# Two-layer conditioned transformer with linear-attention, Fourier and softmax-attention mixer

A Trainium2 kernel in Tile, and a series of changes to it. Each change is traced through the code, then its result is given.

Each layer runs a feed-forward block, a three-branch mixer and a second feed-forward block over a residual `x` kept in SBUF. `Stream` replays a unit order collected in a dry pass: weights arrive by DMA in `raw` tiles, are split, unless their unit is raw, into `hi` and `lo` parts in `c` tiles up to `SUB_AHEAD` parts early, and TensorE adds three matmuls per block in PSUM tiles of the `mm` or `aux` tag. ScalarE and VectorE evacuate PSUM, and with GpSimd they normalise and apply gates. Modulation chunks and the `gla` and `fourier` generators are advanced between yields of the main generator by `run`. Semaphores come from tracked tile dependencies, and every tag hands out its slots in the order of first writes.

## The inputs

The reference program's inputs, by name, type and shape:

~~~text
x: float32 [1, 256, 1024]
c: float32 [1, 1024]
ctx: float32 [1, 256, 1024]
c_ctx: float32 [1024]
w_mod: float32 [2, 1024, 9216]
b_mod: float32 [2, 9216]
norm_pre: float32 [2, 3, 1024]
norm_post: float32 [2, 3, 1024]
ffn_w_gate: float32 [2, 2, 1024, 2816]
ffn_w_up: float32 [2, 2, 1024, 2816]
ffn_w_down: float32 [2, 2, 2816, 1024]
w_in: float32 [2, 1024, 5824]
gla_w_decay: float32 [2, 2, 16, 256]
gla_b_decay: float32 [2, 2, 256]
gla_norm: float32 [2, 128]
mla_q_norm: float32 [2, 384]
mla_w_uq: float32 [2, 384, 768]
mla_kv_norm: float32 [2, 256]
mla_w_ukv: float32 [2, 256, 1024]
w_branch: float32 [2, 3, 512, 1024]
w_out: float32 [2, 1024, 1024]
~~~

## The kernel

This version passes the check below. Parts that the changes do not touch are left out, as marked.

~~~python
from contextlib import ExitStack
import numpy as np
import concourse.bass as bass
import concourse.tile as tile
from concourse import mybir
F32 = mybir.dt.float32
F32R = mybir.dt.float32r
U32 = mybir.dt.uint32
AF = mybir.ActivationFunctionType
ALU = mybir.AluOpType
AX = mybir.AxisListType
PSUM = bass.MemoryType.PSUM
L = 2
D = 1024
NT = 8
FM = 22
M0 = 3
EPS = 1e-6
TAU = 1.0 / 16.0
SM = 96.0 ** -0.5
UNIT = 1024
SUB = 512
RAW_BUFS = 4
C_BUFS = 40
SUB_AHEAD = 7
PER = 4
V_PRE, V_POST, V_BMOD, V_GLAN, V_QN, V_KVN, V_BDEC, NV = 0, 48, 96, 240, 242, 248, 252, 260
C_ID, C_ONE, C_R, C_MASK, C_MH, C_32, NC_ = 0, 128, 256, 384, 544, 548, 549
X_, K_, V_, G_, CKV_, CQ_, FO_, GA_ = 0, 1, 5, 9, 13, 15, 18, 22
ORDER = ((0, 1, 2), (1, 0, 3))
class _Nil:
    def __getattr__(self, _):
        return self
    def __call__(self, *a, **k):
        return self
    def __getitem__(self, _):
        return self
    def __enter__(self):
        return self
    def __exit__(self, *a):
        return False
class Stream:
    def __init__(self, k, order=None):
        self.k, self.order, self.dry = k, order, order is None
        self.seen = []
        self.cur = None
        if self.dry:
            return
        self.subs = []
        self.unit_subs = []
        for u, (key, n, raw) in enumerate(order):
            ids = []
            if raw:
                ids.append(len(self.subs))
                self.subs.append((u, 0, n, True))
            else:
                h = n if n <= SUB else ((n // 128 + 1) // 2) * 128
                for o in range(0, n, h):
                    ids.append(len(self.subs))
                    self.subs.append((u, o, min(h, n - o), False))
            self.unit_subs.append(ids)
        self.dma = 0
        self.raw_t = {}
        self.left = [len(s) for s in self.unit_subs]
        self.done_units = 0
        self.split = 0
        self.parts = {}
        self.u = -1
        self.s = -1
    def _done(self, u):
        self.left[u] -= 1
        if self.left[u] == 0:
            self.raw_t.pop(u)
    def pump(self):
        k, nc = self.k, self.k.nc
        moved = True
        while moved:
            moved = False
            while self.dma < len(self.order) and (self.dma < RAW_BUFS or self.left[self.dma - RAW_BUFS] == 0):
                key, n, _ = self.order[self.dma]
                t = k.raw_p.tile([128, n], F32, tag="raw", name=f"raw{self.dma}")
                nc.sync.dma_start(t, k.src(key))
                self.raw_t[self.dma] = t
                self.dma += 1
                moved = True
            while self.split < len(self.subs):
                u, o, n, raw = self.subs[self.split]
                if raw:
                    self.split += 1
                    moved = True
                    continue
                if self.split > self.s + SUB_AHEAD or u >= self.dma:
                    break
                t = k.c([2, n], f"w{self.split}", F32R)
                hi, lo = t[:, 0, :], t[:, 1, :]
                w = self.raw_t[u][:, o:o + n]
                nc.scalar.copy(hi, w)
                nc.vector.tensor_tensor(lo, w, hi.bitcast(F32), ALU.subtract)
                self.parts[self.split] = (hi, lo, n)
                self._done(u)
                self.split += 1
                moved = True
    def unit(self, key, n, raw=False):
        if self.dry:
            self.seen.append((key, n, raw))
            return _Nil()
        self.u += 1
        assert self.order[self.u] == (key, n, raw), (self.order[self.u], key, n)
        self.cur = None
        if raw:
            self.s += 1
            self.pump()
            return self.raw_t[self.u]
        self.pos = SUB
        self.cur = (None, None, 0)
    def raw_done(self):
        if not self.dry:
            self._done(self.u)
    def next(self, n=128):
        if self.dry:
            return _Nil(), _Nil()
        hi, lo, size = self.cur
        if hi is None or self.pos >= size:
            if self.cur[0] is not None:
                self.parts.pop(self.s)
# ... lines 126 to 128 left out
            self.pos = 0
        p = self.pos
        self.pos += n
        assert self.pos <= size
        return hi[:, p:p + n], lo[:, p:p + n]
class K:
    def __init__(self, nc, tc, io, order=None):
        self.nc, self.tc, self.io = nc, tc, io
        self.dry = order is None
        self.W = Stream(self, order)
    def src(self, key):
        name, idx, a, b = key
        ap = self.io[name][idx]
        return ap if a is None else ap[:, a:b]
    def pools(self, ctx):
        P = lambda **k: ctx.enter_context(self.tc.tile_pool(**k))
        self.const = P(name="const", bufs=1)
        self.raw_p = P(name="raw", bufs=RAW_BUFS)
        self.c_p = P(name="c", bufs=C_BUFS)
        self.s_p = P(name="s", bufs=7)
        self.t_p = P(name="t", bufs=3)
        self.v_p = P(name="v", bufs=6)
        self.mm_p = P(name="mm", bufs=3, space=PSUM)
        self.aux_p = P(name="aux", bufs=5, space=PSUM)
    def c(self, shape, name, dt=F32):
        return self.c_p.tile([128] + list(shape), dt, tag="c", name=name)
    def rows(self, n, name, dt=F32):
        ts = [self.c([min(2, n - j), 512], f"{name}{j}", dt) for j in range(0, n, 2)]
        return [ts[j // 2][:, j % 2, :] for j in range(n)]
    def split_rows(self, n, name):
        return [self.rows(n, name + w, F32R) for w in "hl"]
    def s(self, name, shape=(512,), dt=F32):
        return self.s_p.tile([128] + list(shape), dt, tag="s", name=name)
    def t(self, name, n=256):
        return self.t_p.tile([128, n], F32, tag="t", name=name)
    def v(self, name, n):
        return self.v_p.tile([128, n], F32, tag=f"v{n}", name=name)
    def mm(self, name):
        return self.mm_p.tile([128, 512], F32, tag="mm", name=name)
    def aux(self, name, shape=(512,)):
        return self.aux_p.tile([128] + list(shape), F32, tag="aux", name=name)
    def setup(self):
        nc, c = self.nc, self.const
        self.cond = c.tile([128, NT, 32], F32, name="cond")
        self.cst = c.tile([128, NC_], F32, name="cst")
        self.vec = c.tile([128, NV], F32, name="vec")
        self.wdec = c.tile([48, 2, 256], F32, name="wdec")
        self.x = c.tile([128, NT, 512], F32, name="x")
        for j in range(4):
            nc.sync.dma_start(self.x[:, 2 * j:2 * j + 2, :], self.io["x"][:, 2 * j:2 * j + 2, :])
        nc.scalar.dma_start(self.cond, self.io["cond"])
        nc.scalar.dma_start(self.cst, self.io["cst"])
        nc.scalar.dma_start(self.vec, self.io["vec"])
        nc.scalar.activation(self.cond, self.cond, AF.Silu)
        self.ident = self.cst[:, C_ID:C_ID + 128]
        self.ones = self.cst[:, C_ONE:C_ONE + 128]
        self.modv = [[None] * 9 for _ in range(L)]
    def setup_late(self):
        nc = self.nc
        nc.scalar.dma_start(self.wdec, self.io["wdec"])
        self.gnh = self.const.tile([128, L], F32, name="gnh")
        nc.vector.tensor_scalar(self.gnh, self.vec[:, V_GLAN:V_GLAN + L], 0.5, None, ALU.mult)
        self.cbc = [self.c([1024], f"cbc{r}") for r in range(2)]
        for r in range(2):
            nc.scalar.dma_start(self.cbc[r], self.io["crow"][r:r + 1, :].broadcast_to([128, 1024]))
            nc.scalar.activation(self.cbc[r], self.cbc[r], AF.Silu)
        self.junk = self.c([1024], "junk")
    def mod_finish(self, l, i, m, ts=slice(0, NT)):
        nc = self.nc
        n = ts.stop - ts.start
        o = V_BMOD + (l * 9 + i) * NT
        mt = m[:, ts, :]
        vb = lambda o: self.vec[:, o + ts.start:o + ts.stop].unsqueeze(2).broadcast_to([128, n, 2])
        nc.vector.tensor_tensor(mt, mt, vb(o), ALU.add)
        which, part = divmod(i, 3)
        g = (l * 3 + which) * NT
        if part == 1:
            nc.vector.scalar_tensor_tensor(mt, mt, 1.0, vb(V_PRE + g), ALU.add, ALU.mult)
        elif part == 2:
            nc.vector.scalar_tensor_tensor(mt, mt, 1.0 if which == 1 else 0.5, vb(V_POST + g), ALU.mult, ALU.mult)
    def mod_chunk(self, l, i):
        nc = self.nc
        m = self.const.tile([128, NT, 2], F32, name=f"m{l}_{i}")
        rs = [1] if l == L - 1 and i > 4 else [0, 1]
        if len(rs) == 1:
            nc.vector.memset(m, 0.0)
        for t in range(NT):
            w = self.W.unit(("wmod", (l, i, t), None, None), 1024, raw=True)
            for r in rs:
                nc.vector.scalar_tensor_tensor(w if r else self.junk, w, 1.0, self.cbc[r], ALU.mult, ALU.mult,
                                               accum_out=m[:, t, r:r + 1])
            self.W.raw_done()
            if t < NT - 1:
                yield
        self.mod_finish(l, i, m)
        self.modv[l][i] = m
    def first_mod(self, t, m2):
        nc = self.nc
        ps = self.aux("mod")
        for u in range(2):
            w = self.W.unit(("wm0", (t, u), None, None), 1024, raw=True)
            for k4 in range(4):
                kt = 4 * u + k4
                for g in range(4):
                    o = 256 * k4 + 64 * g
                    nc.tensor.matmul(ps[32 * g:32 * g + 32, 0:64], lhsT=self.cond[:, kt, :], rhs=w[:, o:o + 64],
                                     start=kt == 0, stop=kt == NT - 1)
            self.W.raw_done()
# ... lines 237 to 242 left out
    def start(self):
        nc = self.nc
        self.new_h("h00")
        bc = self.aux("bc0")
        for hf in range(2):
            self.pre_stats(hf, bc[:, 256 * hf:256 * hf + 256])
        m2 = [self.const.tile([128, NT, 2], F32, name=f"m0_{a}") for a in range(2)]
        self.modv[0][0:2] = m2
        pg = [self.mm("pg") for _ in range(M0)]
        pu = [self.aux("pu") for _ in range(M0)]
        for t in range(NT):
            self.first_mod(t, m2)
            for hf in range(2):
                self.pre_tile(0, 0, hf, t, bc[:, 256 * hf:256 * hf + 256])
            self.W.unit(("wgu0", (t,), None, None), M0 * 256)
            for m in range(M0):
                for p in (pg[m], pu[m]):
                    hi, lo = self.W.next()
                    self.acc(p, hi, lo, self.hi[t], self.lo[t], t == 0, t == NT - 1)
            if t == 1:
                self.setup_late()
        return list(zip(pg, pu))
    def rstd(self, sqs, invd, name, bc=None):
        nc = self.nc
        col = self.ones[:, 0:1]
        if len(sqs) == NT:
            gps = self.aux(name + "g")
            for j in range(NT):
                g = 32 * (j % 4)
# ... lines 272 to 274 left out
            sqs, col = [part], self.cst[:, C_32:C_32 + 1]
        cps = self.aux(name + "c")
        for c in range(2):
            for i, sq in enumerate(sqs):
                nc.tensor.matmul(cps[:, c:c + 1], lhsT=sq[:, 128 * c:128 * c + 128], rhs=col,
                                 start=i == 0, stop=i == len(sqs) - 1)
        v = self.v(name + "v", 2)
        nc.vector.tensor_scalar(v, cps[:, 0:2], invd, EPS, ALU.mult, ALU.add)
        r = self.v(name + "r", 2)
        nc.gpsimd.tensor_tensor(r, v, self.cst[:, C_MH:C_MH + 2], ALU.pow)
        if bc is None:
            bc = self.aux(name + "b")[:, 0:256]
        for c in range(2):
            nc.tensor.matmul(bc[:, 128 * c:128 * c + 128], lhsT=r[:, c:c + 1].broadcast_to([128, 128]), rhs=self.ident,
                             start=True, stop=True)
        return bc
    def new_h(self, name):
        self.hi, self.lo = self.split_rows(NT, name)
    def pre_stats(self, hf, bc=None):
        nc = self.nc
        sl = slice(256 * hf, 256 * hf + 256)
        sqs = []
        for j in range(4):
            sq = self.s("xsq", (2, 256))
            nc.scalar.activation(sq, self.x[:, 2 * j:2 * j + 2, sl], AF.Square)
            sqs += [sq[:, 0, :], sq[:, 1, :]]
        return self.rstd(sqs, 1.0 / D, "pn", bc)
    def pre_tile(self, l, which, hf, t, bc):
        nc = self.nc
        sl = slice(256 * hf, 256 * hf + 256)
        A, B = self.modv[l][3 * which + 1][:, t, hf:hf + 1], self.modv[l][3 * which][:, t, hf:hf + 1]
        tmp = self.t("pnt")
        hi, lo = self.hi[t][:, sl], self.lo[t][:, sl]
        if t % 2 == 0 or t == 1:
            nc.vector.scalar_tensor_tensor(tmp, self.x[:, t, sl], A, bc, ALU.mult, ALU.mult)
            nc.scalar.activation(hi, tmp, AF.Identity, bias=B)
# ... lines 311 to 316 left out
    def prenorm(self, l, which, hf):
        bc = self.pre_stats(hf)
        for t in range(NT):
            self.pre_tile(l, which, hf, t, bc)
    def postnorm(self, hf, out=False):
        nc = self.nc
        sl = slice(256 * hf, 256 * hf + 256)
        bc = self.rstd([q[:, sl] for q in self.ysq], 1.0 / D, "qn")
        for j in range(4):
            yj, xj = self.y[j][:, :, sl], self.x[:, 2 * j:2 * j + 2, sl]
            nc.vector.tensor_tensor(yj, yj, bc.unsqueeze(1).broadcast_to([128, 2, 256]), ALU.mult)
            (nc.vector if j >= 2 else nc.gpsimd).tensor_tensor(xj, xj, yj, ALU.add)
            if out:
                nc.sync.dma_start(self.io["out"][:, 2 * j:2 * j + 2, :], xj)
    def acc(self, ps, hi, lo, rhi, rlo, first, last):
        nc = self.nc
        nc.tensor.matmul(ps, lhsT=hi, rhs=rhi, start=first, stop=False)
        nc.tensor.matmul(ps, lhsT=hi, rhs=rlo, start=False, stop=False)
        nc.tensor.matmul(ps, lhsT=lo, rhs=rhi, start=False, stop=last)
    def dense(self, key, rhi, rlo, t0, name):
        ps = self.mm(name)
        nk = len(rhi)
        self.W.unit(key, nk * 128)
        for kt in range(nk):
            hi, lo = self.W.next()
            self.acc(ps[:, t0:512], hi, lo, rhi[kt][:, t0:512], rlo[kt][:, t0:512], kt == 0, kt == nk - 1)
        return ps
    def dense_pair(self, keys, t0, names):
        if t0:
            return [self.dense(k, self.hi, self.lo, t0, n) for k, n in zip(keys, names)]
        out, blocks = [], []
        for key, n in zip(keys, names):
            self.W.unit(key, 1024)
            blocks.append([self.W.next() for _ in range(NT)])
            out.append(self.mm(n))
        for hf in range(2):
            sl = slice(256 * hf, 256 * hf + 256)
            for ps, bl in zip(out, blocks):
                for kt, (hi, lo) in enumerate(bl):
                    self.acc(ps[:, sl], hi, lo, self.hi[kt][:, sl], self.lo[kt][:, sl], kt == 0, kt == NT - 1)
        return out
    def halves(self, t0):
        return range(t0 // 256, 2)
    def down(self, units, ahi, alo, t0, gate, name, after, tail):
        nc = self.nc
        y = self.y = [self.c([2, 512], f"{name}y{j}") for j in range(4)]
        n = len(ahi)
        accq = None
        first = NT - tail if t0 == 0 else NT
        last = []
        def evac(m, ps, sl, hfs, sq):
            for hf in hfs:
                s_ = slice(256 * hf, 256 * hf + 256)
                nc.scalar.activation(y[m // 2][:, m % 2, s_], ps[:, s_], AF.Copy, scale=gate[:, m, hf:hf + 1])
            nc.scalar.activation(sq[:, sl], ps[:, sl], AF.Square)
        for m in range(NT):
            blocks = []
            ps = self.mm(name) if m < first else None
            for key, size in units(m):
                self.W.unit(key, size)
                for _ in range(size // 128):
                    kt = len(blocks)
                    hi, lo = self.W.next()
                    blocks.append((hi, lo))
                    if ps is not None:
                        self.acc(ps[:, t0:512], hi, lo, ahi[kt][:, t0:512], alo[kt][:, t0:512], kt == 0, kt == n - 1)
                yield
            if ps is None:
                last.append((m, blocks))
                continue
            sq = self.s(name + "q")
# ... lines 388 to 395 left out
        else:
            sqs = [self.s(name + "q") for _ in last]
            self.ysq = [accq] + sqs
            for hf in range(2):
                sl = slice(256 * hf, 256 * hf + 256)
                for (m, blocks), sq in zip(last, sqs):
                    ps = self.mm(name)
                    for kt, (hi, lo) in enumerate(blocks):
                        self.acc(ps[:, sl], hi, lo, ahi[kt][:, sl], alo[kt][:, sl], kt == 0, kt == n - 1)
# ... lines 405 to 407 left out
    def ffn(self, l, i, t0, after):
        nc = self.nc
        ahi, alo = [], []
        pend = None
        def epi(m, pg, pu):
            sg = self.s("sg")
            nc.scalar.activation(sg[:, t0:512], pg[:, t0:512], AF.Silu)
            nc.vector.tensor_tensor(sg[:, t0:512], sg[:, t0:512], pu[:, t0:512], ALU.mult)
            if m % 2 == 0:
                self.at = self.split_rows(2, f"a{m}")
            h, lo = self.at[0][m % 2], self.at[1][m % 2]
            nc.scalar.copy(h[:, t0:512], sg[:, t0:512])
            nc.vector.tensor_tensor(lo[:, t0:512], sg[:, t0:512], h[:, t0:512].bitcast(F32), ALU.subtract)
            ahi.append(h)
            alo.append(lo)
        key = lambda m, w: ("wgu", (l, i, m, w), None, None)
        if (l, i) == (0, 0):
            ps = self.start()
            self.mods = [self.mod_chunk(a, b) for a in range(L) for b in range(9) if (a, b) > (0, 1)]
        else:
            ps = []
            for m in range(0, 2, 2 if t0 else 1):
                ms = range(2) if t0 else [m]
                p = self.dense_pair([key(m_, w) for m_ in ms for w in range(2)], t0, ["pg", "pu"] * len(ms))
                ps += [(p[j], p[j + 1]) for j in range(0, len(p), 2)]
        for m, p in enumerate(ps):
            epi(m, *p)
        for m in range(len(ps), FM):
            pg = self.dense(key(m, 0), self.hi, self.lo, t0, "pg")
            yield
            pu = self.dense(key(m, 1), self.hi, self.lo, t0, "pu")
            epi(m, pg, pu)
            yield
        def units(m):
            for o, n in ((0, 1024), (1024, 896), (1920, 896)):
                yield ("wd", (l, i, m), o, o + n), n
        yield from self.down(units, ahi, alo, t0, self.modv[l][6 * i + 2], "d", after, 1)
    def mixer(self, l, ctx_out, after):
        nc = self.nc
        t0 = 0 if ctx_out else 256
        self.two = ctx_out
        W = self.W
        tabq = self.c([2, 512], "tabq")
        nc.scalar.dma_start(tabq, self.io["tabq"])
        def zin(idx, tt, name):
            return self.dense(("win", (l, idx), None, None), self.hi, self.lo, tt, name)
# ... lines 454 to 457 left out
        nc.vector.tensor_tensor(zr[64:128, :], zx[64:128, :], tabq[64:128, 0, :], ALU.mult)
        ps = self.aux("rk")
        nc.tensor.matmul(ps, lhsT=self.cst[64:128, C_R:C_R + 128], rhs=zr[64:128, :], start=True, stop=True)
        rk = self.s("rks")
# ... lines 462 to 473 left out
        vt = self.rows(4, "vt")
        pv = [self.aux(f"v{c}") for c in range(4)]
        for u in range(4):
            W.unit(("win", (l, V_ + u), None, None), 1024)
# ... lines 478 to 488 left out
        ya = [[], []]
        glas = []
        for pr in range(2):
            sg = self.c([2, 512], "sgl")
            for j in range(2):
# ... lines 494 to 497 left out
                yield
            glas.append(self.gla(l, t0, pr, dec[pr], kq[pr], vt, sg, ya))
        for g in glas:
            self.add_chain(g)
        def normed(idx, n, tt, nv, name):
            z = self.rows(n, name + "z")
            accq = None
            for j in range(n):
                ps = zin(idx + j, tt, name)
                nc.scalar.copy(z[j][:, tt:512], ps[:, tt:512])
                sq = self.s(name + "q")
                nc.scalar.activation(sq[:, tt:512], ps[:, tt:512], AF.Square)
                if accq is None:
                    accq = sq
                else:
                    nc.gpsimd.tensor_tensor(accq[:, tt:512], accq[:, tt:512], sq[:, tt:512], ALU.add)
                yield
            rows = self.rows(2 * n, name, F32R)
            out = [rows[:n], rows[n:]]
            for hf in self.halves(tt):
                sl = slice(256 * hf, 256 * hf + 256)
                bc = self.rstd([accq[:, sl]], 1.0 / (128 * n), name)
                for j in range(n):
                    tmp = self.t(name + "t")
                    nc.vector.scalar_tensor_tensor(tmp, z[j][:, sl], self.vec[:, nv + j:nv + j + 1], bc, ALU.mult, ALU.mult)
                    nc.scalar.copy(out[0][j][:, sl], tmp)
                    nc.vector.tensor_tensor(out[1][j][:, sl], tmp, out[0][j][:, sl].bitcast(F32), ALU.subtract)
            self.ret = out
        yield from normed(CKV_, 2, 0, V_KVN + 2 * l, "ckv")
        ckv = self.ret
        yield from normed(CQ_, 3, t0, V_QN + 3 * l, "cq")
        cq = self.ret
        for g in glas:
            self.drain(g)
        zf = [self.c([2, 512], "zf") for _ in range(2)]
        for j in range(4):
            ps = zin(FO_ + j, t0, "zf")
            nc.scalar.copy(zf[j // 2][:, j % 2, t0:512], ps[:, t0:512])
            yield
        yb = [[], []]
        four = self.fourier(t0, zf, yb)
        self.add_chain(four)
        kk = []
        W.unit(("wukn", (l,), None, None), 1024)
        for p in range(4):
            ps = self.mm("kn")
            for kt in range(2):
                hi, lo = W.next()
                self.acc(ps, hi, lo, ckv[0][kt], ckv[1][kt], kt == 0, kt == 1)
            e, o = self.rows(2, f"kk{p}")
            nc.scalar.copy(e[0:64, :], ps[0:64, :])
            nc.vector.tensor_copy(o[64:128, :], ps[64:128, :])
            nc.vector.tensor_copy(e[64:128, :], rk[64:128, :])
            nc.gpsimd.tensor_copy(o[0:64, :], rk[0:64, :])
            kk.append((e, o))
        vm = self.rows(4, "vm")
        W.unit(("wukv", (l,), None, None), 1024)
        pv = [self.aux(f"vm{c}") for c in range(4)]
        for kt in range(2):
            hi, lo = W.next(512)
# ... lines 558 to 565 left out
        yc = [[], []]
        pend = None
        for p in range(4):
            qs = self.rows(2, "q")
            for hh in range(2):
                ps = self.dense(("wuq", (l, 2 * p + hh), None, None), cq[0], cq[1], t0, "uq")
                nc.vector.tensor_tensor(qs[hh][:, t0:512], ps[:, t0:512], tabq[:, hh, t0:512], ALU.mult)
                yield
            for hf in self.halves(t0):
                for hh in range(2):
                    for qt in range(2):
                        new = (p, hf, hh, qt, self.scores(p, hf, hh, qt, qs[hh], kk))
                        if pend:
                            self.values(*pend, vm, yc)
                        pend = new
                        yield
        self.values(*pend, vm, yc)
        self.drain(four)
        mhi, mlo = self.split_rows(NT, "m")
        ys = [ya, yb, yc]
        for m in range(NT):
            th = []
            for b in range(3):
                ps = zin(GA_ + 8 * b + m, t0, "ga")
                x = self.s("tg")
                nc.scalar.activation(x[:, t0:512], ps[:, t0:512], AF.Tanh, scale=0.5)
                th.append(x)
                yield
            for b in range(3):
                ps = self.mm("br")
                for kt in range(4):
                    if (4 * b + kt) % 6 == 0:
                        o = 128 * (4 * b + kt)
                        W.unit(("wbr", (l, m), o, o + 768), 768)
                    hi, lo = W.next()
                    self.acc(ps[:, t0:512], hi, lo, ys[b][0][kt][:, t0:512], ys[b][1][kt][:, t0:512], kt == 0, kt == 3)
                nc.vector.scalar_tensor_tensor(th[b][:, t0:512], th[b][:, t0:512], 1.0, ps[:, t0:512], ALU.add, ALU.mult)
# ... lines 603 to 608 left out
        def units(m):
            yield ("wout", (l, m), None, None), 1024
        yield from self.down(units, mhi, mlo, t0, self.modv[l][5], "o", after, 2)
    def decays(self, l, zx):
# ... lines 613 to 615 left out
        for pr in range(2):
            for d in range(2):
                ps = self.aux("zd")
                nc.tensor.matmul(ps, lhsT=self.wdec[32 * d:32 * d + 16, l, 128 * pr:128 * pr + 128],
                                 rhs=zx[32 * d:32 * d + 16, :], start=True, stop=True)
# ... lines 621 to 624 left out
                nc.vector.tensor_scalar(mz, ps, bd, 0.0, ALU.add, ALU.min)
                work.append((pr, d, e, mz))
        for pr, d, e, mz in work:
            nc.scalar.activation(e, e, AF.Exp, scale=-1.0)
# ... lines 629 to 638 left out
        for pr in range(2):
# ... lines 640 to 650 left out
            for d in range(2):
                nc.vector.tensor_copy(et[:, 4 * d:4 * d + 4], ex[:, d, (0 if d else 127)::128])
            out.append((cg, ex, kt_, et))
        return out
    def gla(self, l, t0, pr, dec, kq, vt, sg, ya):
# ... lines 656 to 667 left out
        for d in range(2):
            ps = self.aux("ktp")
            for i in range(3):
                sl = slice(128 * i, 128 * i + 128)
# ... lines 672 to 675 left out
        for d in range(2):
            ps = self.aux("u")
            for i, c in enumerate(ORDER[d]):
                for hh in range(2):
                    h = 2 * pr + hh
                    nc.tensor.matmul(ps[64 * hh:64 * hh + 64, 128 * i:128 * i + 128],
                                     lhsT=ktt[:, d, 128 * i + 64 * hh:128 * i + 64 * hh + 64],
                                     rhs=vt[c][:, 128 * h:128 * h + 128], start=True, stop=True)
            nc.scalar.copy(st[:, d, 0:128], ps[:, 0:128])
            for i in (1, 2):
                c = ORDER[d][i]
                nc.vector.scalar_tensor_tensor(st[:, d, 128 * i:128 * i + 128], st[:, d, 128 * i - 128:128 * i],
                                               et[:, 4 * d + c:4 * d + c + 1], ps[:, 128 * i:128 * i + 128], ALU.mult, ALU.add)
        yield
        where = ({1: 0, 2: 1, 3: 2}, {0: 0, 3: 1, 2: 2})
        n = 512 - t0
        nch = n // 128
        sl = slice(t0, 512)
        big = [self.aux(f"big{hh}")[:, 0:n].rearrange("p (c t) -> p c t", t=128) for hh in range(2)]
        A = self.c([2, nch, 128], "A")
        dm = self.s("dm", (2, nch, 32))
        for lv, B in enumerate((64, 32, 16, 8, 4, 2, 1, 0)):
            if B:
                f = self.c([2, n], "f")
                nb = n // (2 * B)
                fa = [f[:, w].rearrange("p (n two b) -> p n two b", two=2, b=B) for w in range(2)]
                cv = [cg[:, d, sl].rearrange("p (n two b) -> p n two b", two=2, b=B) for d in range(2)]
                cm, gm = cv[0][:, :, 0, B - 1:B].broadcast_to([128, nb, B]), cv[1][:, :, 1, 0:1].broadcast_to([128, nb, B])
                nc.vector.tensor_tensor(fa[1][:, :, 1, :], cv[0][:, :, 1, :], cm, ALU.subtract)
                nc.vector.tensor_tensor(fa[1][:, :, 0, :], cv[1][:, :, 0, :], gm, ALU.subtract)
                if B > 1:
                    nc.vector.tensor_tensor(fa[0][:, :, 0, :], cm, cv[0][:, :, 0, :], ALU.subtract)
                    nc.vector.tensor_tensor(fa[0][:, :, 1, :], gm, cv[1][:, :, 1, :], ALU.subtract)
                    nc.scalar.activation(f, f, AF.Exp, scale=TAU)
                    kl = f[:, 0]
                    nc.gpsimd.tensor_tensor(kl, kl, k[:, sl], ALU.mult)
                else:
                    nc.scalar.activation(f[:, 1], f[:, 1], AF.Exp, scale=TAU)
                    kl = k[:, sl]
                ql = f[:, 1]
                nc.vector.tensor_tensor(ql, ql, q[:, sl], ALU.mult)
            else:
# ... lines 718 to 720 left out
            if B >= 16:
                M = max(B, 32)
# ... lines 723 to 734 left out
            else:
                dl = [self.aux(f"dl{hh}")[:, 0:32 * nch].rearrange("p (c t) -> p c t", t=32) for hh in range(2)]
                for c in range(nch):
                    for hh in range(2):
# ... lines 739 to 756 left out
        for hh in range(2):
            h, r = 2 * pr + hh, 64 * hh
            po = self.aux("go")[:, 0:n].rearrange("p (c e) -> p c e", e=128)
            for c_ in range(nch):
                c = t0 // 128 + c_
# ... lines 762 to 777 left out
            yield
            pt = self.aux("got")
            for c_ in range(nch):
                nc.tensor.transpose(pt[:, 128 * c_:128 * c_ + 128], on[:, c_, :], self.ident)
# ... lines 782 to 790 left out
    def fourier(self, t0, zf, yb):
        nc = self.nc
        cc = self.c([256], "dftc")
        tn = self.c([2, 2, 256], "dftn")
        nc.scalar.dma_start(cc, self.io["dft"][:, 0:256])
        nc.scalar.dma_start(tn, self.io["dft"][:, 256:1280])
        for g2 in range(2):
            yt = [self.c([2, 512], "yb" + w, F32R) for w in "hl"]
            for w in range(2):
                yb[w] += [yt[w][:, j, :] for j in range(2)]
            for hf in self.halves(t0):
                P = self.c([2, 2, 256], "fP")
                for g in range(2):
                    ps = self.aux("f1", (2, 256))
                    for n in range(2):
                        s_ = slice(256 * hf + 128 * n, 256 * hf + 128 * n + 128)
# ... lines 807 to 809 left out
                sl = slice(256 * hf, 256 * hf + 256)
                ps = self.aux("f2", (2, 256))
                for g in range(2):
                    for i, (n, w) in enumerate(((0, 0), (1, 0), (0, 1), (1, 1))):
# ... lines 814 to 819 left out
    def scores(self, p, hf, hh, qt, q, kk):
        nc = self.nc
        n = 256 + 256 * hf
        sc = self.aux("sc")[:, 0:n]
        o = 256 * hf + 128 * qt
        nc.tensor.matmul(sc, lhsT=q[:, o:o + 128], rhs=kk[p][hh][:, 0:n], start=True, stop=True)
# ... lines 826 to 834 left out
    def values(self, p, hf, hh, qt, pr, vm, yc):
        nc = self.nc
        nk = 2 + 2 * hf
        h = 2 * p + hh
        if hh == 0 and qt == 0:
            self.po = self.aux("ao", (4, 128))
            if p % 2 == 0 and hf == (0 if self.two else 1):
                self.yct = [self.c([2, 512], "yc" + w, F32R) for w in "hl"]
                for w in range(2):
                    yc[w] += [self.yct[w][:, j, :] for j in range(2)]
        po = self.po[:, 0:2]
        pt = self.aux("pt", (4, 128))
        for i in range(nk):
            nc.tensor.transpose(pt[:, i, :], pr[:, 128 * i:128 * i + 128], self.ident)
        px = self.s("px", (4, 128))
        (nc.scalar.copy if qt else nc.vector.tensor_copy)(px[:, 0:nk], pt[:, 0:nk])
        for i in range(nk):
            nc.tensor.matmul(po[64 * hh:64 * hh + 64, qt, :], lhsT=vm[i][:, 64 * h:64 * h + 64], rhs=px[:, i, :],
                             start=i == 0, stop=i == nk - 1)
        if hh == 1 and qt == 1:
            sl = slice(256 * hf, 256 * hf + 256)
            hi, lo = yc[0][p][:, sl], yc[1][p][:, sl]
            po = po.rearrange("p a b -> p (a b)")
            nc.scalar.copy(hi, po)
            nc.vector.tensor_tensor(lo, po, hi.bitcast(F32), ALU.subtract)
    def add_chain(self, g):
        self.chains.append(g)
    def drain(self, g):
        if g in self.chains:
            for _ in g:
                pass
            self.chains.remove(g)
    def run(self, main, per=1, mods=True):
        for _ in main:
            for _ in range(per):
                if self.chains:
                    g = self.chains[0]
                    if next(g, self) is self:
                        self.chains.remove(g)
            if mods and self.mods:
                if next(self.mods[0], self) is self:
                    self.mods.pop(0)
        for g in list(self.chains):
            self.drain(g)
    def program(self):
        self.chains = []
        self.mods = []
        self.setup()
        phases = [(l, w) for l in range(L) for w in range(3)]
        for n, (l, which) in enumerate(phases):
            last = l == L - 1
            t0 = 256 if last and which == 2 else 0
            nxt = phases[n + 1] if n + 1 < len(phases) else None
            fresh = [True]
            def after(hf):
                self.postnorm(hf, nxt is None)
                if nxt:
                    if fresh[0]:
                        self.new_h(f"h{nxt[0]}{nxt[1]}")
                        fresh[0] = False
                    self.prenorm(*nxt, hf)
            if which == 1:
                self.run(self.mixer(l, not last, after), PER, False)
            else:
                self.run(self.ffn(l, which // 2, t0, after))
def emit(nc, tc, io):
    k = K(_Nil(), _Nil(), _Nil())
    k.pools(_Nil())
    k.program()
    order = k.W.seen
    with ExitStack() as ctx:
        k = K(nc, tc, io, order)
        k.pools(ctx)
        k.program()
# ... lines 909 to 943 left out
def _blocks(w, cols):
    k = w.shape[0] // 128
    return np.ascontiguousarray(w[:, cols].reshape(k, 128, -1, 128).transpose(2, 1, 0, 3)).reshape(-1, 128, k * 128)
def _perm():
    j = np.arange(32)
    return j // 16 * 16 + (j % 16 + 8) % 16
# ... lines 950 to 1015 left out
def kernel(**inputs):
    import concourse.bacc as _bacc
    from concourse.bass_utils import run_bass_kernel_spmd as _run
    arrays = layouts({k: np.asarray(v) for k, v in inputs.items()})
    nc = _bacc.Bacc("TRN2", target_bir_lowering=False, num_devices=1, dynamic_dma_scratch_size=1024)
    io = {k: nc.dram_tensor(k, v.shape, mybir.dt.from_np(v.dtype), kind="ExternalInput").ap() for k, v in arrays.items()}
    io["out"] = nc.dram_tensor("out", (128, NT, 256), F32, kind="ExternalOutput").ap()
    with tile.TileContext(nc) as tc:
        emit(nc, tc, io)
    r = _run(nc, [arrays], core_ids=[0])
    y = r.results[0]["out"]
    return np.ascontiguousarray(y.transpose(2, 1, 0)).reshape(1, 256, D)
~~~

## The check

Each version is built for the chip and then run in the instruction-level simulator with its race detector on. The run must end, and the outputs must be finite and agree with the reference within bounds. A version can fail by a data race (a PSUM bank conflict among them), a semaphore race, a deadlock, NaN or inf, wrong values, a read of memory that it has not written, or a refusal by the build. The simulator fills memory that was never written with NaN and refuses most reads of bytes that still belong to an earlier tile. Tile gives a tile its slot at its first write; tiles of one tag take their slots in the order in which the code first writes them, while other ready work may be reordered; a deadlock over slots is found when the kernel is built.

## Change 1, to the kernel above

~~~diff
--- before.py
+++ after.py
@@ -21,8 +21,8 @@
 UNIT = 1024
 SUB = 512
 RAW_BUFS = 4
-C_BUFS = 40
-SUB_AHEAD = 7
+C_BUFS = 37
+SUB_AHEAD = 9
 PER = 4
 V_PRE, V_POST, V_BMOD, V_GLAN, V_QN, V_KVN, V_BDEC, NV = 0, 48, 96, 240, 242, 248, 252, 260
 C_ID, C_ONE, C_R, C_MASK, C_MH, C_32, NC_ = 0, 128, 256, 384, 544, 548, 549
@@ -144,12 +144,12 @@
         P = lambda **k: ctx.enter_context(self.tc.tile_pool(**k))
         self.const = P(name="const", bufs=1)
         self.raw_p = P(name="raw", bufs=RAW_BUFS)
-        self.c_p = P(name="c", bufs=C_BUFS)
+        self.c_p = P(name="c", bufs=C_BUFS); self.f_p = P(name="f", bufs=3)
         self.s_p = P(name="s", bufs=7)
         self.t_p = P(name="t", bufs=3)
         self.v_p = P(name="v", bufs=6)
-        self.mm_p = P(name="mm", bufs=3, space=PSUM)
-        self.aux_p = P(name="aux", bufs=5, space=PSUM)
+        self.mm_p = P(name="mm", bufs=4, space=PSUM)
+        self.aux_p = P(name="aux", bufs=4, space=PSUM)
     def c(self, shape, name, dt=F32):
         return self.c_p.tile([128] + list(shape), dt, tag="c", name=name)
     def rows(self, n, name, dt=F32):
@@ -188,6 +188,9 @@
         nc.scalar.dma_start(self.wdec, self.io["wdec"])
         self.gnh = self.const.tile([128, L], F32, name="gnh")
         nc.vector.tensor_scalar(self.gnh, self.vec[:, V_GLAN:V_GLAN + L], 0.5, None, ALU.mult)
+        self.cond_rows()
+    def cond_rows(self):
+        nc = self.nc
         self.cbc = [self.c([1024], f"cbc{r}") for r in range(2)]
         for r in range(2):
             nc.scalar.dma_start(self.cbc[r], self.io["crow"][r:r + 1, :].broadcast_to([128, 1024]))
@@ -425,9 +428,11 @@
             ps = self.start()
             self.mods = [self.mod_chunk(a, b) for a in range(L) for b in range(9) if (a, b) > (0, 1)]
         else:
+            if self.mods:
+                self.cond_rows()
             ps = []
-            for m in range(0, 2, 2 if t0 else 1):
-                ms = range(2) if t0 else [m]
+            for m in range(0, 2, 2):
+                ms = range(2)
                 p = self.dense_pair([key(m_, w) for m_ in ms for w in range(2)], t0, ["pg", "pu"] * len(ms))
                 ps += [(p[j], p[j + 1]) for j in range(0, len(p), 2)]
         for m, p in enumerate(ps):
@@ -527,8 +532,6 @@
         ckv = self.ret
         yield from normed(CQ_, 3, t0, V_QN + 3 * l, "cq")
         cq = self.ret
-        for g in glas:
-            self.drain(g)
         zf = [self.c([2, 512], "zf") for _ in range(2)]
         for j in range(4):
             ps = zin(FO_ + j, t0, "zf")
@@ -581,6 +584,8 @@
                         yield
         self.values(*pend, vm, yc)
         self.drain(four)
+        for g in glas:
+            self.drain(g)
         mhi, mlo = self.split_rows(NT, "m")
         ys = [ya, yb, yc]
         for m in range(NT):
@@ -696,7 +701,7 @@
         dm = self.s("dm", (2, nch, 32))
         for lv, B in enumerate((64, 32, 16, 8, 4, 2, 1, 0)):
             if B:
-                f = self.c([2, n], "f")
+                f = self.f_p.tile([128, 2, n], F32, tag="f", name="f")
                 nb = n // (2 * B)
                 fa = [f[:, w].rearrange("p (n two b) -> p n two b", two=2, b=B) for w in range(2)]
                 cv = [cg[:, d, sl].rearrange("p (n two b) -> p n two b", two=2, b=B) for d in range(2)]
~~~

The change cuts `C_BUFS` to 37, raises `SUB_AHEAD` to 9, moves `f` to its own pool, rebalances PSUM to four `mm` and four `aux`, pairs two FFN blocks, reissues `cond_rows`, and drains `glas` later. Two things are to be checked: whether `bc0`, the three `pu` and each `mod` tile in `start` fit four `aux` slots, and whether `vm{c}` gets its slots beside an unfinished `gla`.

`start` takes `bc = self.aux("bc0")` once, and `pre_tile` is given it for every `t` from 0 to 7; its printed branch, for even `t` and `t` = 1, reads it. The three `pu` tiles are first written in the `wgu0` block at `t` = 0 and accumulate until `t == NT - 1`; their reader `epi` comes after `start` returns. From `t` = 0 on, `bc0` and three `pu` hold 1 + 3 = 4 slots, all that `aux` now has.

At `t` = 1 `first_mod` opens `ps = self.aux("mod")`, a fifth tile, and its first matmul waits. `bc0` is free no earlier than after `pre_tile` at `t` = 6, and each `pu` only after its matmuls with `self.hi[7]`. But `pre_tile` at `t` = 1 takes `A` and `B` from `self.modv[0][0:2]`, the `m2` passed to `first_mod(t, m2)`, so it needs the waiting `mod`. The fourth `mm` slot belongs to another tag. The circle is closed.

`vm{c}` asks for four `aux` tiles in `mixer`, the second phase. `start` is in the first phase, so the build stops before `vm{c}` matters.

Verdict: it deadlocks.

Result: the version deadlocked.

~~~text
DeadlockException: Deadlock detected!
Tile mod_260 (needed by I-261, InstMatmult from kernel.py::237) is waiting for a slot of tag 'aux' of pool 'aux' (bufs=4); all of that tag's slots are held by bc0_103, pu_165, pu_166, pu_167.
Tile raw8_310 (needed by I-311, InstDMACopy from kernel.py::82) is waiting for a slot of tag 'raw' of pool 'raw' (bufs=4); all of that tag's slots are held by raw3_175, raw4_199, raw6_234, raw7_277.
If the tiles on a line above must be live at the same time, raise bufs= for their tag or give some of them another tag.
  line 1028, in kernel: with tile.TileContext(nc) as tc:
~~~

## Change 2, to the kernel above

~~~diff
--- before.py
+++ after.py
@@ -21,13 +21,16 @@
 UNIT = 1024
 SUB = 512
 RAW_BUFS = 4
-C_BUFS = 40
-SUB_AHEAD = 7
-PER = 4
+FIRST_BUFS = 4
+C_BUFS = 37
+SUB_AHEAD = 9
+PER = 8
 V_PRE, V_POST, V_BMOD, V_GLAN, V_QN, V_KVN, V_BDEC, NV = 0, 48, 96, 240, 242, 248, 252, 260
 C_ID, C_ONE, C_R, C_MASK, C_MH, C_32, NC_ = 0, 128, 256, 384, 544, 548, 549
 X_, K_, V_, G_, CKV_, CQ_, FO_, GA_ = 0, 1, 5, 9, 13, 15, 18, 22
 ORDER = ((0, 1, 2), (1, 0, 3))
+DFT = (0, 128, 256, 385, 512, 641)
+N_DFT = DFT[-1]
 class _Nil:
     def __getattr__(self, _):
         return self
@@ -60,6 +63,7 @@
                     self.subs.append((u, o, min(h, n - o), False))
             self.unit_subs.append(ids)
         self.dma = 0
+        self.held = [], []
         self.raw_t = {}
         self.left = [len(s) for s in self.unit_subs]
         self.done_units = 0
@@ -71,17 +75,28 @@
         self.left[u] -= 1
         if self.left[u] == 0:
             self.raw_t.pop(u)
+    def load(self):
+        k = self.k
+        if self.dry:
+            return
+        key, n, _ = self.order[self.dma]
+        first = key[0] == "wm0"
+        t = k.c([n], f"raw{self.dma}") if first else k.raw_p.tile([128, n], F32, tag="raw", name=f"raw{self.dma}")
+        self.held[first].append(self.dma)
+        k.nc.sync.dma_start(t, k.src(key))
+        self.raw_t[self.dma] = t
+        self.dma += 1
     def pump(self):
         k, nc = self.k, self.k.nc
         moved = True
         while moved:
             moved = False
-            while self.dma < len(self.order) and (self.dma < RAW_BUFS or self.left[self.dma - RAW_BUFS] == 0):
-                key, n, _ = self.order[self.dma]
-                t = k.raw_p.tile([128, n], F32, tag="raw", name=f"raw{self.dma}")
-                nc.sync.dma_start(t, k.src(key))
-                self.raw_t[self.dma] = t
-                self.dma += 1
+            while self.dma < len(self.order):
+                first = self.order[self.dma][0][0] == "wm0"
+                n = FIRST_BUFS if first else RAW_BUFS
+                if len(self.held[first]) >= n and self.left[self.held[first][-n]]:
+                    break
+                self.load()
                 moved = True
             while self.split < len(self.subs):
                 u, o, n, raw = self.subs[self.split]
@@ -144,12 +159,12 @@
         P = lambda **k: ctx.enter_context(self.tc.tile_pool(**k))
         self.const = P(name="const", bufs=1)
         self.raw_p = P(name="raw", bufs=RAW_BUFS)
-        self.c_p = P(name="c", bufs=C_BUFS)
+        self.c_p = P(name="c", bufs=C_BUFS); self.f_p = P(name="f", bufs=3)
         self.s_p = P(name="s", bufs=7)
         self.t_p = P(name="t", bufs=3)
         self.v_p = P(name="v", bufs=6)
-        self.mm_p = P(name="mm", bufs=3, space=PSUM)
-        self.aux_p = P(name="aux", bufs=5, space=PSUM)
+        self.mm_p = P(name="mm", bufs=4, space=PSUM)
+        self.aux_p = P(name="aux", bufs=4, space=PSUM)
     def c(self, shape, name, dt=F32):
         return self.c_p.tile([128] + list(shape), dt, tag="c", name=name)
     def rows(self, n, name, dt=F32):
@@ -188,6 +203,9 @@
         nc.scalar.dma_start(self.wdec, self.io["wdec"])
         self.gnh = self.const.tile([128, L], F32, name="gnh")
         nc.vector.tensor_scalar(self.gnh, self.vec[:, V_GLAN:V_GLAN + L], 0.5, None, ALU.mult)
+        self.cond_rows()
+    def cond_rows(self):
+        nc = self.nc
         self.cbc = [self.c([1024], f"cbc{r}") for r in range(2)]
         for r in range(2):
             nc.scalar.dma_start(self.cbc[r], self.io["crow"][r:r + 1, :].broadcast_to([128, 1024]))
@@ -425,9 +443,11 @@
             ps = self.start()
             self.mods = [self.mod_chunk(a, b) for a in range(L) for b in range(9) if (a, b) > (0, 1)]
         else:
+            if self.mods:
+                self.cond_rows()
             ps = []
-            for m in range(0, 2, 2 if t0 else 1):
-                ms = range(2) if t0 else [m]
+            for m in range(0, 2, 2):
+                ms = range(2)
                 p = self.dense_pair([key(m_, w) for m_ in ms for w in range(2)], t0, ["pg", "pu"] * len(ms))
                 ps += [(p[j], p[j + 1]) for j in range(0, len(p), 2)]
         for m, p in enumerate(ps):
@@ -527,8 +547,6 @@
         ckv = self.ret
         yield from normed(CQ_, 3, t0, V_QN + 3 * l, "cq")
         cq = self.ret
-        for g in glas:
-            self.drain(g)
         zf = [self.c([2, 512], "zf") for _ in range(2)]
         for j in range(4):
             ps = zin(FO_ + j, t0, "zf")
@@ -581,6 +599,8 @@
                         yield
         self.values(*pend, vm, yc)
         self.drain(four)
+        for g in glas:
+            self.drain(g)
         mhi, mlo = self.split_rows(NT, "m")
         ys = [ya, yb, yc]
         for m in range(NT):
@@ -696,7 +716,7 @@
         dm = self.s("dm", (2, nch, 32))
         for lv, B in enumerate((64, 32, 16, 8, 4, 2, 1, 0)):
             if B:
-                f = self.c([2, n], "f")
+                f = self.f_p.tile([128, 2, n], F32, tag="f", name="f")
                 nb = n // (2 * B)
                 fa = [f[:, w].rearrange("p (n two b) -> p n two b", two=2, b=B) for w in range(2)]
                 cv = [cg[:, d, sl].rearrange("p (n two b) -> p n two b", two=2, b=B) for d in range(2)]
~~~

The change draws `wm0` tiles from `c` through `load`, sets `PER` to 8, resizes `c`, `mm` and `aux`, gives `f` a pool, reissues `cond_rows`, and drains `glas` later. Two things are to be checked: whether `pump` through `held` admits `wm0` tiles only as `c` slots can free, and whether `bc0`, three `pu` and each `mod` tile in `start` fit four `aux` slots.

`load` appends every `wm0` index to `held[1]`, and `pump` breaks while `self.left[self.held[first][-n]]` is nonzero with `n` = 4. For a raw unit `left` reaches 0 in `raw_done`, which follows the matmuls that read the tile. At most four `wm0` tiles therefore have reads still to be emitted. Beside them `c` carries eight `h00` tiles, `cbc` and `junk` (three), and at most ten parts, s to s + 9: at most 25 of 37 slots. This place holds.

In `start`, `bc0` is written before the loop and passed to `pre_tile` at all eight values of `t`; the printed branch, for even `t` and `t` = 1, reads it. At `t` = 0 the `mod` tile comes and goes before the three `pu` tiles are first written, which collect sums through `t` = 7. That leaves 4 - 4 = 0 `aux` slots.

The `mod` tile of `t` = 1 needs one. No `pu` closes before `self.hi[7]` exists, and `bc0` is still to be read by `pre_tile` at `t` = 1, 2, 4 and 6 at least. The round at `t` = 1 reads `m2`, which `first_mod` fills from that `mod` tile. Each waits for the other, and the build deadlocks.

Verdict: it deadlocks.

Result: the version deadlocked.

~~~text
DeadlockException: Deadlock detected!
Tile mod_270 (needed by I-271, InstMatmult from kernel.py::252) is waiting for a slot of tag 'aux' of pool 'aux' (bufs=4); all of that tag's slots are held by bc0_103, pu_165, pu_166, pu_167.
Tile raw24_650 (needed by I-651, InstDMACopy from kernel.py::86) is waiting for a slot of tag 'raw' of pool 'raw' (bufs=4); all of that tag's slots are held by raw14_410, raw17_490, raw20_568, raw23_648.
If the tiles on a line above must be live at the same time, raise bufs= for their tag or give some of them another tag.
  line 1043, in kernel: with tile.TileContext(nc) as tc:
~~~

## Change 3, to the kernel above

~~~diff
--- before.py
+++ after.py
@@ -21,13 +21,16 @@
 UNIT = 1024
 SUB = 512
 RAW_BUFS = 4
-C_BUFS = 40
-SUB_AHEAD = 7
-PER = 4
+FIRST_BUFS = 4
+C_BUFS = 37
+SUB_AHEAD = 9
+PER = 8
 V_PRE, V_POST, V_BMOD, V_GLAN, V_QN, V_KVN, V_BDEC, NV = 0, 48, 96, 240, 242, 248, 252, 260
 C_ID, C_ONE, C_R, C_MASK, C_MH, C_32, NC_ = 0, 128, 256, 384, 544, 548, 549
 X_, K_, V_, G_, CKV_, CQ_, FO_, GA_ = 0, 1, 5, 9, 13, 15, 18, 22
 ORDER = ((0, 1, 2), (1, 0, 3))
+DFT = (0, 128, 256, 385, 512, 641)
+N_DFT = DFT[-1]
 class _Nil:
     def __getattr__(self, _):
         return self
@@ -60,6 +63,7 @@
                     self.subs.append((u, o, min(h, n - o), False))
             self.unit_subs.append(ids)
         self.dma = 0
+        self.held = [], []
         self.raw_t = {}
         self.left = [len(s) for s in self.unit_subs]
         self.done_units = 0
~~~

The change lowers `C_BUFS` to 37, raises `SUB_AHEAD` to 9 and `PER` to 8, and adds `FIRST_BUFS`, `DFT`, `N_DFT` and `held`, which nothing outside these added lines reads yet. Two things are to be checked: whether 37 `c` slots suffice for weight parts split further ahead beside `down`'s activations and `y` tiles, and whether `mixer`'s tiles, with `f` still in `c`, find slots at the new chain pace.

In `ffn(0, 0)`, `down` reads 22 activation rows, stored two per tile as hi and lo: 22 `c` tiles. `y` adds four, `cbc` and `junk` three. Each `yield` lets in one raw `wmod` unit, and `pump` loads a unit only when `left` of the unit four before it is 0, so at most five of the nine parts ahead are split. With the part in use, that is at most 22 + 4 + 3 + 5 + 1 = 35 of 37 for every block before the last. The last block keeps its six parts in `last`, so some parts ahead then wait for slots, but the matmuls that free those six and the 22 read only `c` tiles already written, so nothing closes a circle here.

In layer 0's `mixer`, when `p` = 1 first writes its `q`, 30 `c` tiles are still to be used: `cbc` and `junk` three, `h01` eight, `cq` three, `tabq` one, `kk1` to `kk3`, `vm` two, `yb` four, `ya` as many (its creation is left out, but `ys` reads both alike), `yc` two. Let s be that `p`'s first `wuq` part; parts through s + 9 precede `q`.

Both `uq` of `p` = 1 and the first of `p` = 2 fill the three `mm` slots, consuming parts s to s + 2. Parts s + 3 to s + 9 remain: 30 + 7 = 37. `q` needs a `c` slot; part s + 3 needs an `mm` slot; the held `uq` tiles are read only by multiplies into `qs`, `p` = 1 first. The circle closes.

Verdict: it deadlocks.

Result: the version deadlocked.

~~~text
DeadlockException: Deadlock detected!
Tile uq_5989 (needed by I-5993, InstMatmult from kernel.py::337) is waiting for a slot of tag 'mm' of pool 'mm' (bufs=3); all of that tag's slots are held by uq_5768, uq_5784, uq_5973.
Tile q0_5767 (needed by I-5783, InstTensorTensor from kernel.py::576) is waiting for a slot of tag 'c' of pool 'c' (bufs=37); all of that tag's slots are held by cbc0_338, cbc1_339, cq0_5049, cq2_5050, cq4_5051, h01h0_3260, h01h2_3261, h01h4_3262, h01h6_3263, h01l0_3264, h01l2_3265, h01l4_3266, h01l6_3267, junk_344, kk10_5409, kk20_5426, kk30_5438, tabq_3506, vm0_5443, vm2_5444, w273_5386, w274_5415, w275_5449, w276_5466, w277_5575, w278_5591, w279_5769, yah_4658, yah_5207, yal_4659, yal_5208, ybh_5489, ybh_5531, ybl_5490, ybl_5532, ych_5629, ycl_5630.
[cut]
~~~
